# A change to a kernel

A Trainium2 kernel in raw Bass. Each change is traced through the code before it is run; then its result is given, and at the end why.

## The inputs

From the reference program:

~~~python
D_MODEL = 1024
BATCH = 1
SEQ = 512
DEPTH = 2
N_MEM = 256
EPS = 1e-6
SC_WIDTH = D_MODEL // 2
SC_GROUPS = 8
CONV_K = 3
POOL_WIDTH = D_MODEL // 2
POOL_WINDOWS = (2, 4, 8, 16)
POOL_GROUP = POOL_WIDTH // len(POOL_WINDOWS)
EVEN_IN = 3 * SC_WIDTH + POOL_WIDTH
EVEN_MIX = SC_WIDTH + POOL_WIDTH
ML_HEADS = 4
ML_HEAD_DIM = 128
ML_WIDTH = ML_HEADS * ML_HEAD_DIM
ML_CHUNK = 64
MLA_HEADS = 8
QK_NOPE = 64
QK_ROPE = 32
V_DIM = 64
Q_LORA = 384
KV_LORA = 256
MLA_WIDTH = MLA_HEADS * V_DIM
Q_BLOCK = 128
ROPE_THETA = 10000.0
ODD_SIZES = (ML_WIDTH, ML_WIDTH, ML_WIDTH, ML_WIDTH, 2 * ML_HEADS, Q_LORA, KV_LORA, QK_ROPE)
ODD_SPLIT = tuple(int(v) for v in np.cumsum(ODD_SIZES)[:-1])
ODD_IN = sum(ODD_SIZES)
ODD_MIX = ML_WIDTH + MLA_WIDTH
XA_HEADS = 4
XA_HEAD_DIM = 128
XA_WIDTH = XA_HEADS * XA_HEAD_DIM
FFN_HIDDEN = ((8 * D_MODEL + 3 * 256 - 1) // (3 * 256)) * 256
N_EVEN = (DEPTH + 1) // 2
N_ODD = DEPTH // 2
D_MIX = D_MODEL
N_DIRS = 2
DN_HEADS = 4
DN_DK = 128
def setup_inputs(seed=0):
    out = dict(first_inputs(seed))
    for name, value in second_inputs(seed + 1).items():
        if name != "x":
            out[name + "_2"] = value
    return out
def setup_inputs(seed=0):
    import zlib
    import numpy as np
    out = dict(_drawn_inputs(seed))
    spreads = {}
    factors = {'norm_xattn_g': 4.639,
     'mem_norm_g': 3.179,
     'od_q_norm_g': 8.0,
     'od_kv_norm_g': 6.548,
     'ffn1_norm_2': 3.444,
     'dn_norm_2': 19.439,
     'hy_f_freq_2': 8.0,
     'hy_norm_2': 13.217,
     'ffn2_norm_2': 5.882,
     'final_norm_2': 8.42}
    for name, (base, spread) in spreads.items():
        noise = np.random.default_rng([zlib.crc32(name.encode()), seed]).standard_normal(out[name].shape)
        drawn = base * np.exp(spread * noise) if base else spread * noise
        out[name] = __import__('jax').numpy.asarray(drawn.astype(out[name].dtype))
    for name, factor in factors.items():
        out[name] = (out[name] * factor).astype(out[name].dtype)
    return out
~~~

## The kernel

This version passes the check below. Parts that the changes do not touch are left out, as marked.

~~~python
from contextlib import ExitStack
import numpy as np
import concourse.bass as bass
from concourse import mybir
ALU = mybir.AluOpType
ACT = mybir.ActivationFunctionType
AX = mybir.AxisListType
F32 = mybir.dt.float32
F32R = mybir.dt.float32r
P = 128
S = 512
TC = S // P
D = 1024
KD = D // P
M_MEM = 256
# ... lines 16 to 27 left out
    def __init__(self, kind, name="", gain="", src="", dest="", out="", chunks=0, n=0, c0=0, d0=0, k0=0,
                 nb=0, kc=0, upb=1, bpu=1, scale=1.0, layer=0, step=0, half=False, whole=False, first=0, hold=False):
        self.kind, self.name = kind, name
        self.gain = gain
        self.src, self.c0 = src, c0
# ... lines 33 to 37 left out
        self.nb, self.kc, self.upb, self.bpu = nb, kc, upb, bpu
        self.layer, self.step = layer, step
        self.first = first
# ... lines 41 to 44 left out
        self.late = False
def linear(name, nblocks, kc, upb=1, bpu=1, out="fm", **kw):
# ... lines 47 to 59 left out
def schedule():
# ... lines 61 to 91 left out
    stages += [Stage("rms", gain="final2", src="X", c0=0, chunks=0, n=KD)]
    u = b = h = norms = ffns = squares = 0
# ... lines 94 to 100 stand in the diff
        if st.kind in ("norm", "rms"):
            plain += not st.late
            if st.src == "X" and prev is not None and prev.out == "resid":
# ... lines 104 to 106 left out
        st.opens = st.kind == "linear" and prev is not None and prev.late
# ... lines 108 to 111 left out
        elif st.kind not in ("silu_qk", "rope", "net", "prep"):
            scaled = False
        prev = st
        st.next_unit = u
        st.u0, st.b0, st.h0, st.nrm, st.ffn, st.sq0 = u, b, h, norms, ffns, squares
        st.nth = seen.get(st.kind, 0)
# ... lines 118 to 137 left out
    for n, st in enumerate(hyenas):
        st.nrm_hy = n
    for st in stages:
        st.n_blocks = b
        st.last = st.kind == "linear" and st.u0 + st.nu == u
# ... lines 143 to 147 left out
def units_plain(w, kc=None):
    kc = w.shape[0] // P
# ... lines 150 to 163 left out
    for st in stages:
# ... lines 165 to 230 left out
    at, out = 0, {}
# ... lines 232 to 248 left out
    return np.concatenate([vals[k] for k in where], 1)
def param2_columns():
    out, at = {}, 0
# ... lines 252 to 258 left out
def pack_params2(t):
    vals = {"final2": cols_of(t["final_norm_2"])}
    for l in range(2):
        c5, c3 = t["dn_conv_2"][l], t["hy_conv_2"][l]
        rows64 = np.stack([t["hy_f_b1_2"][l], t["hy_f_b2_2"][l], t["hy_f_b3_2"][l], t["hy_f_freq_2"][l]], 1)
        vals.update({
# ... lines 265 to 273 left out
            f"skip{l}": np.concatenate([cols_of(t["hy_skip_2"][l][o]) for o in range(2)], 1),
            f"mlp{l}": np.pad(rows64, ((0, 64), (0, 0)))})
    where, _ = param2_columns()
    return np.concatenate([vals[k] for k in where], 1)
# ... lines 278 to 284 stand in the diff
        at += v.shape[1]
    return where, np.concatenate(list(parts.values()), 1).astype(np.float32)
def hyena_constants():
    f32 = np.float32
    t = np.linspace(0.0, 1.0, S, dtype=f32)[:, None]
    bands = 16
    ang = (f32(2.0 * np.pi / S) * np.arange(S, dtype=f32)[:, None]) * np.linspace(1e-4, bands - 1, bands, dtype=f32)[None]
    ang = ang.astype(np.float64)
    feats = np.concatenate([t, np.cos(ang), -np.sin(ang)], 1).astype(f32)
# ... lines 294 to 302 stand in the diff
    fwd = np.stack([np.cos(a), np.sin(a)], 1)
    tt = np.arange(S).reshape(256, 2).T
    b = w.reshape(2, P).T[:, None, :, None] * tt[None, :, None, :]
    inv = np.stack([np.cos(b), np.sin(b)], 1) / 512
    mats = np.concatenate([fwd.reshape(P, -1), inv.reshape(P, -1)], 1)
# ... lines 308 to 311 left out
def const_columns():
# ... lines 313 to 327 left out
    parts = {"ident": ident, "invcnt": invcnt.reshape(P, -1), "mask": mask, "tri": tri, "rot": rot, "freq": freq[idx % half][:, None]}
    at, where = 0, {}
# ... lines 330 to 333 left out
def build(nc, wall, xT, memT, params, consts, pos, poolw, params2, consts2, feats, decays, mats, filters, out):
# ... lines 335 to 340 left out
    with ctx:
        top = [(nc.sbuf_base + 31) // 32 * 32]
        def place(name, shape, dt=F32, at=None):
            size = 4 * int(np.prod(shape[1:]))
            size = (size + 31) // 32 * 32
            where = top[0] if at is None else at
            if at is None:
                top[0] += size
            assert where + size <= nc.sbuf_usable_end, (name, where + size, nc.sbuf_usable_end)
            return nc.alloc_sbuf_tensor_at(name, shape, dt, offset=where)
        def arena(start):
            at = [start]
            def put(name, shape, dt=F32):
                t = place(name, shape, dt, at=at[0])
                at[0] += (4 * int(np.prod(shape[1:])) + 31) // 32 * 32
                return t
            put.at = at
            return put
        def sem(name):
            return ctx.enter_context(nc.semaphore(name))
        X = place("X", [P, KD, S])
        hh_at = top[0]
        HH = place("HH", [P, KD, S], F32R)
        hl_at = top[0]
        HL = place("HL", [P, KD, S], F32R)
        raw_at = top[0]
        RAW = [place(f"RAW{i}", [P, TILES * P]) for i in range(2)]
        WH = [place(f"WH{i}", [P, TILES * P], F32R) for i in range(2)]
        WL = [place(f"WL{i}", [P, TILES * P], F32R) for i in range(2)]
# ... lines 370 to 375 left out
        T = place("T", [P, 2, S])
        SQ = place("SQ", [P, 2, S])
# ... lines 378 to 380 left out
        put = arena(low)
        HIDH = put("HIDH", [P, KF, S], F32R)
        HIDL = put("HIDL", [P, KF, S], F32R)
        put = arena(low)
# ... lines 385 to 396 left out
        put = arena(low)
# ... lines 398 to 403 left out
        put = arena(low)
# ... lines 405 to 416 left out
        put = arena(put.at[0] - 4 * (2 + 4 + 8 + 8) * S)
# ... lines 418 to 439 left out
        ACC = ctx.enter_context(nc.psum_tensor("ACC", [P, 4, S], F32))
        MIX = ctx.enter_context(nc.psum_tensor("MIX", [P, 4, S], F32))
# ... lines 442 to 451 left out
        h_hi = sem("h_hi")
        h_ready = sem("h_ready")
# ... lines 454 to 456 left out
        sq_ready = sem("sq_ready")
# ... lines 458 to 535 left out
        dn_e1 = sem("dn_e1")
        dn_dg = sem("dn_dg")
        dn_dt = sem("dn_dt")
        dn_kv = sem("dn_kv")
        dn_qe = sem("dn_qe")
        dn_at = sem("dn_at")
        dn_zero = sem("dn_zero")
# ... lines 543 to 560 left out
        dn_o = sem("dn_o")
        dn_oc = sem("dn_oc")
        hy_w = sem("hy_w")
        hy_wo = sem("hy_wo")
        hy_m = sem("hy_m")
        hy_mi = sem("hy_mi")
        hy_lin = sem("hy_lin")
# ... lines 568 to 576 stand in the diff
        hy_zt = sem("hy_zt")
        hy_ztc = sem("hy_ztc")
        hy_a = sem("hy_a")
        hy_y = sem("hy_y")
        hy_z = sem("hy_z")
# ... lines 582 to 611 left out
        pcol2, n_par2 = param2_columns()
# ... lines 613 to 619 stand in the diff
        HY = put("HY", [P, 12, S])
# ... lines 621 to 633 left out
        WMLP = put("WMLP", [64, 192])
# ... lines 635 to 639 left out
        put = arena(hh_at)
        AT = put("AT", [P, 4, 2, TC, P])
        XIT = put("XIT", [P, 2, 4 * TC, P])
        put = arena(raw_at)
        XI = put("XI", [P, 2, 4 * TC, P])
# ... lines 645 to 648 left out
        put = arena(put.at[0] + 4 * 1024)
# ... lines 650 to 654 left out
        blocks_out = nc.dram_tensor("blocks_out", (P, 32, 32), F32).ap()
        put = arena(hy_low)
        FWD = put("FWD", [P, 2, 2, 2, 256])
        INV = put("INV", [P, 2, 2, 2, 256])
# ... lines 659 to 670 stand in the diff
        DEST.update({"DQ": DQ, "DZ": DZ, "HY": HY})
        for n, (at, w) in pcol2.items():
# ... lines 673 to 676 left out
        def _(sp):
            sp.dma_start(X[:], xT).then_inc(x_landed, 16)
            def load(st, i, j):
                n, add = unit_of(st, i, j)
                if not (isinstance(i, int) and n + add < 2):
                    sp.wait_ge(w_hi, n + add - 1)
                    sp.wait_ge(w_lo, n + add - 1)
# ... lines 684 to 690 left out
            for st in stages:
                if st.kind == "delta":
                    L = st.layer
                    for h in range(4):
                        sp.wait_ge(dn_at, 4 * L + h + 1)
# ... lines 696 to 700 left out
                    sp.wait_ge(blocks_sent, 512 * (L + 1))
                    sp.dma_start(BG[0:64], blocks_in[0:64]).then_inc(blocks_landed, 16)
                    sp.dma_start(BA[64:128], blocks_in[64:128]).then_inc(blocks_landed, 16)
# ... lines 704 to 717 stand in the diff
            sp.wait_ge(norm_done, stages[-1].plain + (stages[-1].kind == "rms"))
            sp.dma_start(out, X[:]).then_inc(out_done, 16)
            sp.wait_ge(out_done, 16)
        @block.gpsimd
        def _(pool):
# ... lines 723 to 726 left out
            for st in stages:
# ... lines 728 to 730 left out
                if st.kind == "linear" and st.name == "ffn1_gu":
                    pool.wait_ge(block_done, st.b0)
# ... lines 733 to 770 stand in the diff
                pe.matmul(out_ap, wh, hh, start=first, stop=False)
                pe.matmul(out_ap, wh, hl, start=False, stop=False)
                return pe.matmul(out_ap, wl, hh, start=False, stop=last)
            def pe_linear(st):
# ... lines 775 to 777 left out
                def period(i):
                    upp = 2 * st.upb
                    bpp = 2 * st.bpu
                    for j in in_period(st, i):
# ... lines 782 to 787 left out
                        for q in range(st.upb):
# ... lines 789 to 794 left out
                            if first_block and not tcs:
                                for k in ks:
                                    pe.wait_ge(h_ready, st.hin + k + 1)
                                    for m in range(2):
                                        c0 = (t0 + 2 * k + m) * P
                                        last = three(ACC[:, 2 * pair + m, :], WH[slot][:, c0:c0 + P], WL[slot][:, c0:c0 + P],
                                                     HH[:, k, :], HL[:, k, :], k == 0, k == st.kc - 1)
                            elif tcs:
                                for tc in range(tcs):
                                    if second_block and tc == 2:
                                        late_scale(st.norm)
                                    for k in ks:
                                        if tc == 0 and not st.whole:
                                            pe.wait_ge(h_ready, st.hin + k + 1)
# ... lines 809 to 812 left out
                                        last = three(o, th, tl, wh, wl, k == 0, k == st.kc - 1)
                            else:
                                for m in range(1 if st.half and isinstance(i, int) and i * bpp + j == st.nb - 1 else 2):
                                    if second_block and m == 1:
                                        late_scale(st.norm)
                                    for k in ks:
# ... lines 819 to 823 left out
                                        last = three(ACC[:, 2 * pair + m, 0:width],
# ... lines 825 to 936 left out
            def pe_delta(st):
# ... lines 938 to 951 left out
                def products(h):
                    if h:
                        pe.wait_ge(dn_at, 4 * L + h)
                    for c in range(TC):
                        cs = slice(c * P, c * P + P)
# ... lines 957 to 1034 left out
                def output(p, s):
# ... lines 1036 to 1038 left out
                    if s:
                        for d in range(2):
                            for a in range(2):
                                h, b, cs = 2 * p + a, 2 * d + a, slice(at[d] * P, at[d] * P + P)
# ... lines 1043 to 1045 left out
                    for d in range(2):
                        for a in range(2):
                            h, b, cs = 2 * p + a, 2 * d + a, slice(at[d] * P, at[d] * P + P)
                            mm = pe.matmul(MIX[:, 2 + a, cs], UB[:, b, :], AT[:, h, d, at[d], :], start=(s == 0 and d == 0),
# ... lines 1050 to 1055 stand in the diff
                products(0)
                sums_of_g(2)
                turn(1)
                products(1)
                sums_of_g(3)
# ... lines 1061 to 1067 stand in the diff
                right(0, 1, 0)
                right_turned(0, 0, 0)
# ... lines 1070 to 1122 left out
            def pe_net(st):
                n = 3 * st.layer + st.step
                if st.step == 0:
                    pe.wait_ge(hy_w, 32 * (st.layer + 1))
                    rhs, rows = FEAT[:], 33
                else:
                    pe.wait_ge(hy_sin, n)
                    rhs, rows = T[0:64, 1, :], 64
                pe.matmul(MIX[0:64, 1, :], WMLP[0:rows, 64 * st.step:64 * st.step + 64], rhs, start=True, stop=True)\
# ... lines 1132 to 1165 stand in the diff
                        p, kc = q // 2, q % 2
                        for m in range(4):
                            first = p + 2 * P * kc
# ... lines 1169 to 1175 stand in the diff
                        for m in range(4):
                            for p in range(2):
                                for cs in range(2):
                                    mm = pe.matmul(MIX[:, m, 256 * p:256 * p + 256], ZS[:, fc, 2 * p + cs, m * P:m * P + P],
# ... lines 1180 to 1297 left out
        def _(act):
            step = Steps(act, act_step)
            def split_hi(n, add, i):
                if n >= n_units and isinstance(add, int):
                    return
                act.wait_ge(w_landed[n % 2], add * 8 + 16 * (n // 2 + 1))
                if not (isinstance(i, int) and n + add < 2):
                    act.wait_ge(unit_done, n + add - 1)
                act.activation(WH[n % 2][:], RAW[n % 2][:], ACT.Copy).then_inc(w_hi, 1)
# ... lines 1307 to 1420 left out
            def act_mem_norm(st):
                act.wait_ge(mem_landed, 16)
                act.wait_ge(sq_used, st.sq0)
                for c in range(KD):
                    if c >= 2:
                        act.wait_ge(mem_summed, c - 1)
                    act.activation(SQ[:, c % 2, 0:M_MEM], MEM[:, c, :], ACT.Square).then_inc(mem_squared, 1)
# ... lines 1428 to 1434 left out
            def act_prep(st):
# ... lines 1436 to 1453 left out
                    act.activation(GL[:, 5], GL[:, 2], ACT.Ln, bias=ONES[:, 0:1]).then_inc(dn_ge, 1)
# ... lines 1455 to 1461 stand in the diff
                        a = act.activation(GT[:, 3 + k], GT[:, k], ACT.Exp)
                    a.then_inc(dn_ge, 1)
            def act_delta(st):
# ... lines 1465 to 1467 left out
                def decays(h):
                    o = 4 * L + h
                    sums = ACC[:, 0:2] if h % 2 == 0 else MIX[:, 2:4]
                    act.wait_ge(dn_dg, o + 1)
                    act.activation(DT[:, h], DT[:, h], ACT.Exp).then_inc(dn_dt, 1)
                    if h >= 2:
                        act.wait_ge(dn_qe, o - 1)
                    act.activation(E1[:, h, :], sums[:, 0, :], ACT.Exp)
                    act.activation(T[:, h % 2, :], sums[:, 1, :], ACT.Exp).then_inc(dn_e1, 1)
                def copy_tokens(h):
# ... lines 1478 to 1480 left out
                    act.activation(DQ[:, 4 + h:9 + h:4, :], MIX[:, 0:2, :], ACT.Copy).then_inc(dn_kv, 1)
                def grown_keys(p, a):
                    h = 2 * p + a
                    act.wait_ge(dn_kv, 4 * L + h + 1)
                    act.wait_ge(blocks_solved, L + 1)
                    if p:
                        act.wait_ge(dn_uw, 4 * L + a + 1)
                    for d in range(2):
                        for c in range(TC):
                            k = act.activation(KG[:, a, d, c, :], DQ[:, 4 + h, c * P:c * P + P], ACT.Copy, scale=EG[:, d, c, h:h + 1])
                    k.then_inc(dn_kgd, 1)
                def copy_left(p, a, lev):
                    act.wait_ge(dn_y, 8 * L + 4 * p + 2 * lev + a + 1)
                    act.activation(YS[:, a].rearrange("p d c n -> p d (c n)"), ACC[:, 2 * a:2 * a + 2, :], ACT.Copy).then_inc(dn_yc, 1)
                def copy_keys(p, a):
                    act.wait_ge(dn_uw, 4 * L + 2 * p + a + 1)
                    act.activation(WT[:, 2 * p + a].rearrange("p d c n -> p d (c n)"), ACC[:, 2 * a:2 * a + 2, :], ACT.Copy,
# ... lines 1498 to 1503 stand in the diff
                def copy_out(p):
# ... lines 1505 to 1519 stand in the diff
                copy_keys(0, 1)
# ... lines 1521 to 1536 left out
                for h in range(4):
# ... lines 1538 to 1540 left out
                    act.activation(SQ[:, h % 2, :], DQ[:, 8 + h, :], ACT.Square).then_inc(dn_sq, 1)
# ... lines 1542 to 1544 left out
            def act_net(st):
                if st.step < 2:
                    act.wait_ge(hy_arg, 3 * st.layer + st.step + 1)
# ... lines 1548 to 1565 stand in the diff
                act.activation(COS[:], ANG[:, 3, :], ACT.Sin).then_inc(rope_tables, 1)
            def act_mla(st):
                act.wait_ge(rope_done, 1)
                act.activation(KM[64:96, :, :], SQ[0:32, 0, :].unsqueeze(1).to_broadcast([32, 8, S]), ACT.Copy).then_inc(kr_spread, 1)
# ... lines 1570 to 1585 left out
            def copy_causal(st, h):
                if h >= 2:
                    act.wait_ge(ma_out, h - 1)
                act.activation(MPT[:, 1280 * (h % 2):1280 * (h % 2) + 1280],
                               MIX[:, 0:3, :].rearrange("p a b -> p (a b)")[:, 0:1280], ACT.Copy).then_inc(ma_copied, 1)
# ... lines 1591 to 1614 left out
            def square_head(h):
# ... lines 1616 to 1618 left out
                act.activation(SQ[:, h % 2, :], LU[:, h, :], ACT.Square).then_inc(ml_usq, 1)
# ... lines 1620 to 1626 left out
        def _(v):
            step = Steps(v, dve_step)
            def split_lo(n, add, i):
                v.wait_ge(w_hi, n + add + 1)
                v.tensor_tensor(WL[n % 2][:], RAW[n % 2][:], WH[n % 2][:], ALU.subtract).then_inc(w_lo, 1)
            def dve_linear(st):
                per = {"ffn": 2, "even": 7, "conv5": 14, "conv3": 6}.get(st.out, 0)
                n0 = step.n + st.opens
                scale = RS_OD if st.name[:3] == "od_" else RS[:]
# ... lines 1636 to 1641 stand in the diff
                    for j in in_period(st, i):
# ... lines 1643 to 1652 left out
                        if st.opens and isinstance(i, int) and i == j == 0:
                            v.wait_ge(scale_ready, st.norm.nrm + 1)
# ... lines 1655 to 2020 left out
            def dve_delta(st):
# ... lines 2022 to 2028 left out
                def differences(h):
# ... lines 2030 to 2032 left out
                    v.tensor_tensor(DT[:, h], DT[:, h], negs.unsqueeze(2).to_broadcast([P, 2, TC, P]), ALU.min).then_inc(dn_dg, 1)
                def grown_queries(h):
                    v.wait_ge(dn_e1, 4 * L + h + 1)
                    step(v.tensor_tensor(E1[:, h, :], E1[:, h, :], DQ[:, h, :], ALU.mult))
                    v.tensor_tensor(DQ[:, h, :], DQ[:, h, :], T[:, h % 2, :], ALU.mult).then_inc(dn_qe, 1)
                def matrices(h):
                    v.wait_ge(dn_dt, 4 * L + h + 1)
# ... lines 2040 to 2048 stand in the diff
                        tmp = BT[:, 0:m * n].rearrange("p (m n) -> p m n", m=m)
                        step(v.tensor_tensor(tmp, BA[:, j + 1:32, j:j + 1].to_broadcast([P, m, n]),
                                             BX[:, j:j + 1, 0:n].to_broadcast([P, m, n]), ALU.mult))
                        done = v.tensor_tensor(BX[:, j + 1:32, 0:n], BX[:, j + 1:32, 0:n], tmp, ALU.subtract)
                        if j < 30:
                            step(done)
# ... lines 2055 to 2060 stand in the diff
                        v.transpose(XI[:, 1, m].rearrange("p c n -> p (c n)"), XIT[:, 1, m].rearrange("p c n -> p (c n)")).then_inc(dn_xt, 1)
                def corner(tile, a, h, d, rows, cols):
                    return v.tensor_scalar(tile[rows, d, TC * h:TC * h + TC, cols],
                                           ACC[rows, 2 * a + d, :].rearrange("p (c n) -> p c n", c=TC)[:, :, cols], -1.0, None, ALU.mult)
# ... lines 2065 to 2078 left out
                def keep_last(p, a):
# ... lines 2080 to 2082 left out
                    corner(XIT, a, h, 1, slice(64, 128), slice(0, 64)).then_inc(dn_tc, 1)
                four = lambda ap: ap.rearrange("p (d a n) -> p d a n", d=2, a=2)
                spread = lambda k, p, s: GT[:, k, :, s, 2 * p:2 * p + 2].unsqueeze(3).to_broadcast([P, 2, 2, P])
# ... lines 2086 to 2091 stand in the diff
                        step(v.tensor_tensor(pairs(STE), pairs(ST[:, (s - 1) % 2]), spread(10, p, s), ALU.mult))
# ... lines 2093 to 2106 left out
                v.tensor_tensor(GT[:, 9, 0], BETA[:, 0], ELG[:, 0], ALU.mult)
# ... lines 2108 to 2113 stand in the diff
                keep_right(0, 0)
# ... lines 2115 to 2142 left out
                for h in range(5):
# ... lines 2144 to 2148 left out
                    if h:
                        c = h - 1
                        v.wait_ge(dn_scale, 8 * L + 4 + h)
                        v.wait_ge(h_ready, st.h0 + c - 1)
# ... lines 2153 to 2156 left out
                        v.tensor_tensor(HL[:, c, :], slot, HH[:, c, :], ALU.subtract).then_inc(h_ready, 1)
            def dve_net(st):
# ... lines 2159 to 2165 stand in the diff
                step(v.tensor_scalar(b, a, TURN, ROUND, ALU.mult, ALU.add))
                step(v.tensor_scalar(b, b, ROUND, None, ALU.subtract))
# ... lines 2168 to 2170 left out
                v.tensor_scalar(a, a, PI_IN, -PI_IN, ALU.min, ALU.max).then_inc(hy_arg, 1)
            def dve_hyena(st):
                L = st.layer
                def combine(n, fc, dst):
                    bank = (ACC, MIX)[fc]
                    v.wait_ge(hy_odd, n + fc + 1)
                    v.tensor_tensor(dst[:, fc, 0, :], bank[:, 0, :], T[:, 0, :], ALU.add)
                    v.tensor_tensor(dst[:, fc, 1, :], bank[:, 0, :], T[:, 0, :], ALU.subtract)
                    v.tensor_tensor(dst[:, fc, 2, :], bank[:, 2, :], T[:, 1, :], ALU.add)
                    v.tensor_tensor(dst[:, fc, 3, :], T[:, 1, :], bank[:, 2, :], ALU.subtract).then_inc(hy_spd, 1)
# ... lines 2181 to 2184 left out
                def sines(fc):
                    step(v.tensor_tensor(PT2[:, 0:2, :], ZS[:, fc, 0:2, :], KS[:, fc, 2:4, :], ALU.mult))
                    step(v.tensor_tensor(PT2[:, 2:4, :], ZS[:, fc, 2:4, :], KS[:, fc, 0:2, :], ALU.mult))
                    step(v.tensor_tensor(YT[:, 2:4, :], PT2[:, 0:2, :], PT2[:, 2:4, :], ALU.add))
                    v.tensor_tensor(ZS[:, fc, 0, :], YT[:, 0, :], YT[:, 1, :], ALU.add)
# ... lines 2190 to 2220 stand in the diff
                        z = HY[:, m, :].rearrange("p (t two) -> p t two", two=2)
                        step(v.scalar_tensor_tensor(z, z, par(f"skip{L}", 4 * o + m), y, ALU.mult, ALU.add))
                        v.tensor_tensor(HY[:, m, :], HY[:, m, :], HY[:, 4 + 4 * o + m, :], ALU.mult).then_inc(hy_z, 1)
# ... lines 2224 to 2265 left out
~~~

## The check

Each version is built for the chip and then run in the instruction-level simulator with its race detector on. The run must end, and the outputs must be finite and agree with the reference within bounds. A version can fail by a data race, a semaphore race, a deadlock, NaN or inf, wrong values, a read of memory that it has not written, or a refusal by the build. The simulator fills memory that was never written with NaN and refuses most reads of bytes that still belong to an earlier tile.

## Change 1, to the kernel above

~~~diff
--- before.py
+++ after.py
@@ -94,7 +94,11 @@
     seen = {}
     prev = None
     plain = 0
+    reader = None
     for st in stages:
+        st.reader = reader
+        if st.kind == "norm" and st.src == "X":
+            reader = st
         st.plain = plain
         st.late = st.kind == "norm" and st.src == "X"
         st.own, st.early = st.n, 0
@@ -278,7 +282,10 @@
 def const2_columns():
     i = np.arange(P)
     negs = [np.where(i[None, :] < i[:, None], NEG, 0.0), np.where(i[None, :] > i[:, None], NEG, 0.0)]
-    parts = {"negs": np.concatenate(negs, 1), "triT": i[:, None] >= i[None, :]}
+    slow, fast = np.log(1e-2) / 1.5, np.log(1e-2) / 0.3
+    deltas = np.abs(np.linspace(slow, fast, 512, dtype=np.float32)).astype(np.float64)
+    parts = {"negs": np.concatenate(negs, 1), "triT": i[:, None] >= i[None, :],
+             "grow": np.broadcast_to(np.exp(deltas / (S - 1)), (P, 512))}
     at, where = 0, {}
     for k, v in parts.items():
         where[k] = (at, v.shape[1])
@@ -294,9 +301,7 @@
     slow, fast = np.log(1e-2) / 1.5, np.log(1e-2) / 0.3
     deltas = np.abs(np.linspace(slow, fast, 512, dtype=f32))
     plain = np.exp(-t.astype(np.float64) * deltas)
-    late = np.concatenate([np.zeros((1, 512)), plain[:-1]])
-    dec = np.stack([plain, late], 1).reshape(2, P, 2, 2, 512)
-    dec = dec.transpose(1, 2, 0, 3, 4).reshape(P, 4, 2, 512)
+    dec = plain.reshape(2, P, 2, 512).transpose(1, 2, 0, 3).reshape(P, 4, 512)
     w = 2 * np.pi * (np.arange(256) + 0.5) / 1024
     times = np.arange(S).reshape(2, P, 2).transpose(1, 2, 0)
     a = times[..., None] * w
@@ -568,9 +573,19 @@
         hy_arg = sem("hy_arg")
         hy_sin = sem("hy_sin")
         hy_zero = sem("hy_zero")
-        hy_dec = [sem(f"hy_dec{i}") for i in range(2)]
-        hy_f = sem("hy_f")
-        hy_fd = sem("hy_fd")
+        x_out = sem("x_out")
+        x_back = sem("x_back")
+        kf_dec = sem("kf_dec")
+        kf_w = sem("kf_w")
+        kf_grown = sem("kf_grown")
+        kf_fwd = sem("kf_fwd")
+        kf_f = sem("kf_f")
+        kf_fd = sem("kf_fd")
+        kf_sp = sem("kf_sp")
+        kf_ev = sem("kf_ev")
+        kf_out = [sem(f"kf_out{i}") for i in range(2)]
+        kf_back = [sem(f"kf_back{i}") for i in range(2)]
+        kf_k = sem("kf_k")
         hy_sp = sem("hy_sp")
         hy_odd = sem("hy_odd")
         hy_spd = sem("hy_spd")
@@ -613,7 +628,7 @@
         ccol2, cvals2 = const2_columns()
         PAR2 = place("PAR2", [P, n_par2], at=mem_at)
         CON2 = place("CON2", [P, cvals2.shape[1]], at=mem_at + (4 * n_par2 + 31) // 32 * 32)
-        assert 4 * (n_par2 + cvals2.shape[1]) + 32 < 4 * KD * M_MEM
+        grow = CON2[:, ccol2["grow"][0]:ccol2["grow"][0] + 512]
         negs = CON2[:, ccol2["negs"][0]:ccol2["negs"][0] + 2 * P].rearrange("p (d n) -> p d n", d=2)
         triT = CON2[:, ccol2["triT"][0]:ccol2["triT"][0] + P]
         put = arena(low)
@@ -659,12 +674,21 @@
         KS = put("KS", [P, 2, 4, S])
         ZS = put("ZS", [P, 2, 4, S])
         FS = put("FS", [P, 2, 4, S])
-        WOUT = put("WOUT", [64, 2, S])
         hd_at = mem_at + (4 * n_par2 + 31) // 32 * 32 + 4 * cvals2.shape[1]
-        HD = place("HD", [64, S + 1], at=hd_at)
+        HD = place("HD", [P, S + 1], at=hd_at)
         assert hd_at + 4 * (S + 8) <= mem_at + 4 * KD * M_MEM
         ZT = FS[:, 0]
-        DEC = place("DEC", [P, 2, 2, S], at=hh_at + 4 * 4 * S)
+        x_at = hh_at - 4 * KD * S
+        WF = place("WF", [P, 2, 2, S], at=x_at)
+        DEC = place("DEC", [P, 4, S], at=x_at + 4 * 4 * S)
+        FS0 = place("FS0", [P, 2, 4, S], at=hl_at)
+        FS1 = place("FS1", [P, 4, S], at=raw_at + 4 * 4 * S)
+        FS1A = place("FS1A", [P, 2, S], at=raw_at + 4 * (8 + 6) * S)
+        FS1B = place("FS1B", [P, 2, S], at=raw_at + 4 * (8 + 8 + 2) * S)
+        FWK = place("FWK", [P, 2, 2, 2, 256], at=raw_at + 4 * (8 + 8 + 4) * S)
+        KR = [place(f"KR{o}", [P, 2, 4, S], at=raw_at + 4 * 8 * o * S) for o in range(2)]
+        x_kept = nc.dram_tensor("x_kept", (P, KD, S), F32).ap()
+        spectra = nc.dram_tensor("spectra", (2, P, 2, 4, S), F32).ap()
         PT2 = place("PT2", [P, 4, S], at=hh_at + 4 * 4 * S)
         YT = place("YT", [P, 4, S], at=hl_at + 4 * 4 * S)
         FEAT = place("FEAT", [33, S], at=(nc.sbuf_usable_end - 4 * S) // 32 * 32)
@@ -704,14 +728,15 @@
                     sp.wait_ge(blocks_solved, L + 1)
                     sp.dma_start(blocks_out, BX[:]).then_inc(solved_sent, 16)
                     sp.wait_ge(solved_sent, 16 * (L + 1))
-                    sp.wait_ge(dn_zero, 2 * L + 2)
+                    sp.wait_ge(dn_zero, 3 * L + 3)
                     for p in range(2):
                         for b in range(4):
                             rows = slice(32 * b, 32 * b + 32)
                             for d, dst in ((0, XI), (1, XIT)):
                                 src = blocks_out.rearrange("(d b p m) r x -> d b p r m x", d=2, b=4, p=2)[d, b, p]
                                 sp.dma_start(dst[rows, d, 8 * p:8 * p + 8, rows], src).then_inc(solved_landed[p], 16)
-                    sp.wait_ge(dn_o, 2 * L + 2)
+                if st.kind == "hyena":
+                    sp.wait_ge(kf_k, 2 * st.layer + 2)
                 if st.kind == "linear":
                     periods(sp, st, lambda i: [load(st, i, j) for j in range(len(in_period(st, i)) * st.upb // st.bpu)])
             sp.wait_ge(block_done, n_blocks)
@@ -733,38 +758,49 @@
                     pool.dma_start(PAR2[:], params2).then_inc(par2_landed, 16)
                     pool.dma_start(CON2[:], consts2).then_inc(par2_landed, 16)
                 if st.kind == "delta":
+                    l = st.layer
                     pool.wait_ge(block_done, st.b0)
+                    pool.dma_start(FWK[:].rearrange("p a b c d -> p (a b c d)"), mats[:, 0:2048]).then_inc(kf_fwd, 16)
+                    pool.wait_ge(kf_grown, 2 * l + 2)
                     pool.memset(BX[:], 0.0)
-                    pool.memset(XI[:, 0], 0.0)
-                    pool.memset(XIT[:, 1], 0.0).then_inc(dn_zero, 1)
-                    pool.wait_ge(dn_zero, 2 * st.layer + 1)
+                    pool.memset(XI[:, 0], 0.0).then_inc(dn_zero, 1)
+                    pool.wait_ge(dn_zero, 3 * l + 1)
                     pool.memset(BX[:].rearrange("p r x -> p (r x)")[:, 0:1024:33], 1.0).then_inc(dn_zero, 1)
-                    wout = filters[st.layer][:, 192:].rearrange("p (b o n) -> p o b n", b=2, o=2)
-                    pool.wait_ge(hy_arg, 3 * st.layer + 3)
-                    pool.wait_ge(dn_o, 2 * st.layer + 2)
-                    pool.dma_start(WOUT[:], wout[:, 0]).then_inc(hy_wo, 16)
+                    pool.wait_ge(kf_fd, 8 * l + 8)
+                    pool.dma_start(X[:], x_kept).then_inc(x_back, 16)
+                    for n in range(8):
+                        o, fc, i = n // 4, n // 2 % 2, n % 2
+                        if n == 4:
+                            pool.wait_ge(kf_sp, 4 * l + 2)
+                            pool.memset(XIT[:, 1], 0.0).then_inc(dn_zero, 1)
+                        pool.wait_ge(kf_ev, 8 * l + n + 1)
+                        pool.dma_start(spectra[o, :, fc, 2 * i:2 * i + 2], (SQ, T)[i][:]).then_inc(kf_out[i], 16)
+                    pool.wait_ge(dn_o, 2 * l + 2)
+                    pool.dma_start(FWD[:].rearrange("p a b c d -> p (a b c d)"), mats[:, 0:2048]).then_inc(hy_m, 16)
+                    for i in range(2):
+                        pool.wait_ge(kf_out[i], 64 * (l + 1))
+                    pool.dma_start(KR[0][:], spectra[0]).then_inc(kf_back[0], 16)
+                    pool.dma_start(INV[:].rearrange("p a b c d -> p (a b c d)"), mats[:, 2048:4096]).then_inc(hy_mi, 16)
+                    pool.dma_start(KR[1][:], spectra[1]).then_inc(kf_back[1], 16)
                 if st.kind == "net" and st.step == 0:
+                    l = st.layer
                     pool.wait_ge(block_done, st.b0 - 6)
-                    pool.dma_start(WMLP[:], filters[st.layer][:, 0:192]).then_inc(hy_w, 16)
+                    pool.dma_start(WMLP[:], filters[l][:, 0:192]).then_inc(hy_w, 16)
                     pool.dma_start(FEAT[:], feats).then_inc(hy_w, 16)
-                if st.kind == "hyena":
-                    l = st.layer
-                    pool.wait_ge(h_ready, st.h0)
-                    wout = filters[l][:, 192:].rearrange("p (b o n) -> p o b n", b=2, o=2)
-                    for o in range(2):
-                        if o:
-                            pool.wait_ge(hy_f, 8 * l + 4)
-                            pool.dma_start(WOUT[:], wout[:, 1]).then_inc(hy_wo, 16)
-                        for q in range(4):
-                            n = 8 * l + 4 * o + q
-                            if q < 2 and n >= 4:
-                                pool.wait_ge(hy_z, 8 * l + 4 * o)
-                            if q >= 2:
-                                pool.wait_ge(hy_fd, n - 1)
-                            pool.dma_start(DEC[:, q % 2], decays[:, q]).then_inc(hy_dec[q % 2], 16)
-                            if n % 8 == 1:
-                                pool.dma_start(FWD[:].rearrange("p a b c d -> p (a b c d)"), mats[:, 0:2048]).then_inc(hy_m, 16)
-                                pool.dma_start(INV[:].rearrange("p a b c d -> p (a b c d)"), mats[:, 2048:4096]).then_inc(hy_mi, 16)
+                    pool.dma_start(x_kept, X[:]).then_inc(x_out, 16)
+                    pool.wait_ge(x_out, 16 * (l + 1))
+                    pool.wait_ge(h_ready, st.reader.h0 + KD)
+                    pool.wait_ge(sq_ready, st.reader.sq0 + KD)
+                    wout = filters[l][:, 192:].rearrange("p (b o n) -> p b o n", b=2, o=2)
+                    pool.dma_start(DEC[:], decays).then_inc(kf_dec, 16)
+                    for k in range(2):
+                        pool.dma_start(WF[0:64, :, k, :], wout[:, 0]).then_inc(kf_w, 16)
+                    pool.dma_start(WF[64:P, :, 0, :], wout[:, 1]).then_inc(kf_w, 16)
+                    pool.wait_ge(kf_w, 48 * (l + 1))
+                    pool.tensor_tensor(WF[64:P, :, 0, :], WF[64:P, :, 0, :], grow[64:P].unsqueeze(1).to_broadcast([64, 2, S]), ALU.mult)\
+                        .then_inc(kf_grown, 1)
+                    pool.wait_ge(kf_grown, 2 * l + 1)
+                    pool.tensor_scalar(WF[64:P, :, 1, :], WF[64:P, :, 0, :], -1.0, None, ALU.mult).then_inc(kf_grown, 1)
         @block.tensor
         def _(pe):
             def three(out_ap, wh, wl, hh, hl, first, last):
@@ -1050,6 +1086,36 @@
                                            stop=(s == TC - 1), skip_group_check=True)
                     if s == TC - 1:
                         mm.then_inc(dn_o, 1)
+                def filters_made(o, q):
+                    p, kc = q // 2, q % 2
+                    bank = (ACC[:, 0:2], MIX[:, 2:4], MIX[:, 0:2], ACC[:, 2:4])[q]
+                    if o:
+                        pe.wait_ge(kf_fd, 8 * L + q + 1)
+                    elif q < 2:
+                        pe.wait_ge(dn_e1, 4 * L + 3 + q)
+                        pe.wait_ge(dn_dg, 4 * L + 3 + q)
+                    elif q == 2:
+                        pe.wait_ge(dn_kv, 4 * L + 4)
+                    else:
+                        pe.wait_ge(dn_at, 4 * L + 4)
+                    first = 1 + p + 2 * P * kc
+                    for k in range(2):
+                        mm = pe.matmul(bank[:, k, :], HD[:, first:first + 2 * P - 1:2], WF[:, o, k, :], start=True, stop=True)
+                    mm.then_inc(kf_f, 1)
+                def filter_spectrum(o, fc):
+                    bank = (ACC, MIX)[fc]
+                    if o == 0:
+                        pe.wait_ge(kf_fd, 8 * L + 8)
+                    else:
+                        pe.wait_ge(kf_ev, 8 * L + 2 + 2 * fc)
+                    for cs in range(2):
+                        for p in range(2):
+                            for kc in range(2):
+                                q = 2 * p + kc
+                                src = FS0[:, cs, q, :] if o == 0 else FS1[:, q, :] if cs == 0 else (FS1A, FS1B)[q // 2][:, q % 2, :]
+                                mm = pe.matmul(bank[:, 2 * cs + p, :], FWK[:, cs, p, kc, fc * P:fc * P + P], src,
+                                               start=(kc == 0), stop=(kc == 1))
+                    mm.then_inc(kf_sp, 1)
                 sums_of_g(0)
                 sums_of_g(1)
                 turn(0)
@@ -1061,7 +1127,20 @@
                 turn(2)
                 products(2)
                 turn(3)
+                pe.wait_ge(hy_sin, 3 * L + 3)
+                pe.wait_ge(hy_zero, L + 1)
+                pe.wait_ge(kf_grown, 2 * L + 2)
+                filters_made(0, 0)
                 products(3)
+                for q in (1, 2, 3):
+                    filters_made(0, q)
+                for q in range(4):
+                    filters_made(1, q)
+                pe.wait_ge(kf_fwd, 16 * (L + 1))
+                for o in range(2):
+                    for fc in range(2):
+                        filter_spectrum(o, fc)
+                pe.wait_ge(kf_ev, 8 * L + 8)
                 left(0, 0, 0)
                 left(0, 1, 0)
                 right(0, 0, 0)
@@ -1132,34 +1211,16 @@
                     .then_inc(hy_lin, 1)
             def pe_hyena(st):
                 L = st.layer
-                pe.wait_ge(hy_sin, 3 * L + 3)
-                pe.wait_ge(hy_zero, L + 1)
-                def spectrum(n, a, b):
+                def spectrum(n):
                     for fc, bank in ((0, ACC), (1, MIX)):
-                        for cs, src in ((0, a), (1, b)):
+                        for cs in range(2):
                             for p in range(2):
                                 for kc in range(2):
                                     mm = pe.matmul(bank[:, 2 * cs + p, :], FWD[:, cs, p, kc, fc * P:fc * P + P],
-                                                   src[:, 2 * p + kc, :], start=(kc == 0), stop=(kc == 1))
+                                                   ZT[:, 2 * p + kc, :], start=(kc == 0), stop=(kc == 1))
                         mm.then_inc(hy_sp, 1)
                 for o in range(2):
                     n = 2 * L + o
-                    pe.wait_ge(hy_wo, 16 * (n + 1))
-                    for q in range(4):
-                        p, kc = q // 2, q % 2
-                        if q >= 2 or o:
-                            pe.wait_ge(hy_fd, 4 * n + q - 1 if q >= 2 else 4 * n)
-                        if q < 2 and o:
-                            pe.wait_ge(hy_spd, 4 * n)
-                        for back in range(2):
-                            first = 1 - back + p + 2 * P * kc
-                            mm = pe.matmul(ACC[:, 2 * (q % 2) + back, :], HD[:, first:first + 2 * P - 1:2],
-                                           WOUT[:, back, :], start=True, stop=True)
-                        mm.then_inc(hy_f, 1)
-                    pe.wait_ge(hy_fd, 4 * n + 4)
-                    pe.wait_ge(hy_m, 16 * (L + 1))
-                    spectrum(2 * n, FS[:, 0], FS[:, 1])
-                    pe.wait_ge(hy_spd, 4 * n + 2)
                     if o:
                         pe.wait_ge(hy_z, 8 * L + 4)
                     for q in range(4):
@@ -1169,7 +1230,8 @@
                             mm = pe.transpose(ACC[:, q, m * P:m * P + P], HY[:, m, first:first + 2 * P - 1:2], ident)
                     mm.then_inc(hy_zt, 1)
                     pe.wait_ge(hy_ztc, n + 1)
-                    spectrum(2 * n + 1, ZT, ZT)
+                    pe.wait_ge(hy_m, 16 * (L + 1))
+                    spectrum(n)
                     pe.wait_ge(hy_mi, 16 * (L + 1))
                     for fc in range(2):
                         pe.wait_ge(hy_a, 2 * n + fc + 1)
@@ -1455,7 +1517,8 @@
                 if st.step == 4:
                     act.activation(DQ[:, 8:12, :], DQ[:, 8:12, :], ACT.Silu).then_inc(silu_done, 1)
                     act.wait_ge(hy_arg, 3 * L + 3)
-                    act.activation(HD[:, 1:], T[0:64, 0, :], ACT.Sin).then_inc(hy_sin, 1)
+                    act.activation(HD[0:64, 1:], T[0:64, 0, :], ACT.Sin)
+                    act.activation(HD[64:P, 2:], T[0:64, 0, 0:S - 1], ACT.Sin).then_inc(hy_sin, 1)
                 if st.step == 5:
                     act.wait_ge(dn_gc, 2 * L + 2)
                     for k in range(3):
@@ -1498,6 +1561,8 @@
                                    scale=-1.0).then_inc(dn_wt, 1)
                 def copy_values(p, s):
                     act.wait_ge(dn_u, 8 * L + 4 * p + s + 1)
+                    if p == s == 0:
+                        act.wait_ge(kf_out[0], 64 * (L + 1))
                     if s < TC - 1:
                         act.wait_ge(dn_ube, 6 * L + 3 * p + s + 1)
                     act.activation(SQ[:, 0, :], MIX[:, 0, :], ACT.Copy).then_inc(dn_ub, 1)
@@ -1505,15 +1570,26 @@
                     act.wait_ge(dn_o, 2 * L + p + 1)
                     for a in range(2):
                         act.activation(DQ[:, 8 + 2 * p + a, :], MIX[:, 2 + a, :], ACT.Copy).then_inc(dn_oc, 1)
+                def keep_spectrum(o, fc):
+                    act.wait_ge(kf_sp, 4 * L + 2 * o + fc + 1)
+                    for i in range(2):
+                        if o or fc:
+                            act.wait_ge(kf_out[i], 64 * L + 16 * (2 * o + fc))
+                        act.activation((SQ, T)[i][:], (ACC, MIX)[fc][:, 2 * i:2 * i + 2, :], ACT.Copy).then_inc(kf_ev, 1)
                 decays(0)
                 for h in range(4):
                     if h < 3:
                         decays(h + 1)
                     copy_tokens(h)
+                act.wait_ge(dn_qe, 4 * L + 4)
+                keep_spectrum(0, 0)
+                keep_spectrum(0, 1)
+                keep_spectrum(1, 0)
                 grown_keys(0, 0)
-                grown_keys(0, 1)
+                keep_spectrum(1, 1)
                 copy_left(0, 0, 0)
                 copy_left(0, 1, 0)
+                grown_keys(0, 1)
                 copy_left(0, 0, 1)
                 copy_left(0, 1, 1)
                 copy_keys(0, 0)
@@ -1548,18 +1624,16 @@
                     act.activation(T[0:64, 1, :], T[0:64, 0, :], ACT.Sin).then_inc(hy_sin, 1)
             def act_hyena(st):
                 L = st.layer
-                split_hi(st.next_unit, 0, 0)
                 for o in range(2):
                     n = 2 * L + o
-                    for k in range(2):
-                        for fc, bank in ((0, ACC), (1, MIX)):
-                            act.wait_ge(hy_sp, 4 * n + 2 * k + fc + 1)
-                            if 4 * n + 2 * k + fc > 0:
-                                act.wait_ge(hy_spd, 4 * n + 2 * k + fc)
-                            act.activation(T[:], bank[:, 1:4:2, :], ACT.Copy).then_inc(hy_odd, 1)
-                        if k == 0:
-                            act.wait_ge(hy_zt, n + 1)
-                            act.activation(ZT, ACC[:], ACT.Copy).then_inc(hy_ztc, 1)
+                    act.wait_ge(hy_zt, n + 1)
+                    act.activation(ZT, ACC[:], ACT.Copy).then_inc(hy_ztc, 1)
+                    for fc, bank in ((0, ACC), (1, MIX)):
+                        act.wait_ge(hy_sp, 2 * n + fc + 1)
+                        if 2 * n + fc:
+                            act.wait_ge(hy_spd, 2 * n + fc)
+                        act.activation(T[:], bank[:, 1:4:2, :], ACT.Copy).then_inc(hy_odd, 1)
+                split_hi(st.next_unit, 0, 0)
             def act_rope(st):
                 act.wait_ge(angle_ready, 1)
                 act.activation(SIN[:], ANG[:, 2, :], ACT.Sin)
@@ -1636,6 +1710,8 @@
                 scale2 = scale.unsqueeze(1).to_broadcast([P, 2, S])
                 if st.name == "od_in":
                     v.wait_ge(rope_tables, 1)
+                if st.name[0] == "b" and st.name[2:] == "out":
+                    v.wait_ge(x_back, 16 * (int(st.name[1]) + 1))
                 def period(i):
                     if not (st.opens and isinstance(i, int) and i == 0):
                         step.n = i * per + n0
@@ -2040,9 +2116,17 @@
                     v.wait_ge(dn_kq, 4 * L + h + 1)
                     step(v.tensor_tensor(AT[:, h], DT[:, h], kq[:, :, 0, :].unsqueeze(1).to_broadcast([P, 2, TC, P]), ALU.mult))
                     v.tensor_tensor(DT[:, h], DT[:, h], kq[:, :, 1, :].unsqueeze(1).to_broadcast([P, 2, TC, P]), ALU.mult).then_inc(dn_at, 1)
+                def decayed_filters(o, q):
+                    bank = (ACC[:, 0:2], MIX[:, 2:4], MIX[:, 0:2], ACC[:, 2:4])[q]
+                    v.wait_ge(kf_f, 8 * L + 4 * o + q + 1)
+                    if o == 0:
+                        v.tensor_tensor(FS0[:, :, q, :], bank, DEC[:, q:q + 1, :].to_broadcast([P, 2, S]), ALU.mult).then_inc(kf_fd, 1)
+                    else:
+                        v.tensor_tensor(FS1[:, q, :], bank[:, 0, :], DEC[:, q, :], ALU.mult)
+                        v.tensor_tensor((FS1A, FS1B)[q // 2][:, q % 2, :], bank[:, 1, :], DEC[:, q, :], ALU.mult).then_inc(kf_fd, 1)
                 def solve_blocks():
                     v.wait_ge(blocks_landed, 32 * (L + 1))
-                    v.wait_ge(dn_zero, 2 * L + 2)
+                    v.wait_ge(dn_zero, 3 * L + 2)
                     step(v.tensor_copy(BA[0:64], BG[0:64].rearrange("p r x -> p x r")))
                     for j in range(31):
                         m, n = 31 - j, j + 1
@@ -2055,6 +2139,7 @@
                     done.then_inc(blocks_solved, 1)
                 def turn_blocks(p):
                     v.wait_ge(solved_landed[p], 128 * (L + 1))
+                    v.wait_ge(kf_sp, 4 * L + 4)
                     for h in (2 * p, 2 * p + 1):
                         m = slice(TC * h, TC * h + TC)
                         v.transpose(XIT[:, 0, m].rearrange("p c n -> p (c n)"), XI[:, 0, m].rearrange("p c n -> p (c n)"))
@@ -2086,6 +2171,9 @@
                 pairs = lambda ap: ap.rearrange("p (d a) n -> p d a n", d=2)
                 def decayed_values(p, s):
                     v.wait_ge(dn_u, 8 * L + 4 * p + s + 1)
+                    if p == s == 0:
+                        for i in range(2):
+                            v.wait_ge(kf_out[i], 64 * (L + 1))
                     v.tensor_tensor(pairs(UBE), four(MIX[:, 0, :]), spread(9, p, s), ALU.mult).then_inc(dn_ube, 1)
                 def next_state(p, s):
                     if s:
@@ -2108,6 +2196,11 @@
                 v.tensor_tensor(GT[:, 9, 1], BETA[:, 1, ::-1], ELG[:, 1, ::-1], ALU.mult)
                 v.tensor_copy(GT[:, 10, 0], EL[:, 0])
                 step(v.tensor_copy(GT[:, 10, 1], EL[:, 1, ::-1]))
+                v.wait_ge(kf_dec, 16 * (L + 1))
+                for q in range(4):
+                    decayed_filters(0, q)
+                for q in range(4):
+                    decayed_filters(1, q)
                 solve_blocks()
                 turn_blocks(0)
                 turn_blocks(1)
@@ -2159,7 +2252,7 @@
                 L, i = st.layer, st.step
                 p0 = pcol[f"mlp{L}"][0]
                 if i == 0:
-                    v.memset(HD[:, 0:1], 0.0).then_inc(hy_zero, 1)
+                    v.memset(HD[64:P, 1:2], 0.0).then_inc(hy_zero, 1)
                 v.wait_ge(hy_lin, 3 * L + i + 1)
                 a, b = T[0:64, 0, :], T[0:64, 1, :]
                 step(v.tensor_scalar(a, MIX[0:64, 1, :], PAR2[0:64, p0 + i:p0 + i + 1], PAR2[0:64, p0 + 3:p0 + 4], ALU.add, ALU.mult))
@@ -2190,31 +2283,32 @@
                     v.tensor_tensor(ZS[:, fc, 1, :], YT[:, 2, :], YT[:, 3, :], ALU.subtract)
                     v.tensor_tensor(ZS[:, fc, 2, :], YT[:, 0, :], YT[:, 1, :], ALU.subtract)
                     v.tensor_tensor(ZS[:, fc, 3, :], YT[:, 2, :], YT[:, 3, :], ALU.add).then_inc(hy_a, 1)
+                def filter_spectrum(o):
+                    v.wait_ge(kf_back[o], 16 * (L + 1))
+                    for fc in range(2):
+                        k, r = KS[:, fc], KR[o][:, fc]
+                        v.tensor_tensor(k[:, 0:3:2, :], r[:, 0:3:2, :], r[:, 1:4:2, :], ALU.add)
+                        v.tensor_tensor(k[:, 1, :], r[:, 0, :], r[:, 1, :], ALU.subtract)
+                        last = v.tensor_tensor(k[:, 3, :], r[:, 3, :], r[:, 2, :], ALU.subtract)
+                    last.then_inc(kf_k, 1)
+                filter_spectrum(0)
                 for o in range(2):
                     n = 2 * L + o
-                    for q in range(4):
-                        v.wait_ge(hy_f, 4 * n + q + 1)
-                        v.wait_ge(hy_dec[q % 2], 16 * (2 * n + q // 2 + 1))
-                        a, b = SQ[:, 0, :], SQ[:, 1, :]
-                        step(v.tensor_tensor(a, ACC[:, 2 * (q % 2), :], DEC[:, q % 2, 0, :], ALU.mult))
-                        step(v.tensor_tensor(b, ACC[:, 2 * (q % 2) + 1, :], DEC[:, q % 2, 1, :], ALU.mult))
-                        v.tensor_tensor(FS[:, 0, q, :], a, b, ALU.add)
-                        v.tensor_tensor(FS[:, 1, q, :], a, b, ALU.subtract).then_inc(hy_fd, 1)
-                        v.wait_ge(hy_fd, 4 * n + q + 1)
-                    if o == 0:
-                        split_lo(st.next_unit, 0, 0)
-                    combine(4 * n, 0, KS)
-                    combine(4 * n, 1, KS)
-                    combine(4 * n + 2, 0, ZS)
-                    v.wait_ge(hy_spd, 4 * n + 3)
+                    combine(2 * n, 0, ZS)
+                    v.wait_ge(hy_spd, 2 * n + 1)
+                    v.wait_ge(kf_k, n + 1)
                     cosines(0)
-                    combine(4 * n + 2, 1, ZS)
-                    v.wait_ge(hy_spd, 4 * n + 4)
+                    combine(2 * n, 1, ZS)
+                    v.wait_ge(hy_spd, 2 * n + 2)
                     sines(0)
                     v.wait_ge(hy_a, 2 * n + 1)
                     cosines(1)
                     sines(1)
                     v.wait_ge(hy_a, 2 * n + 2)
+                    if o == 0:
+                        filter_spectrum(1)
+                    else:
+                        split_lo(st.next_unit, 0, 0)
                     for m in range(4):
                         v.wait_ge(hy_y, 4 * n + m + 1)
                         y = MIX[:, m, :].rearrange("p (two t) -> p t two", two=2)
~~~

### Trace

1. Hunks in order.
   - `schedule` gains `st.reader`, the last norm over X.
   - `CON2` gains `grow` (512 columns). `decays` becomes `[P,4,512]`.
   - Semaphores `hy_dec`, `hy_f` and `hy_fd` go; `x_out`, `x_back` and the `kf_*` set come.
   - `HD` spans 128 partitions. `WF` and `DEC` lie over X. `FS0` lies at `hl_at`; `FS1`, `FS1A`, `FS1B`, `FWK` and `KR` lie over the RAW/WH/WL range.
   - SP: `dn_zero` target 3L+3; the `dn_o` wait goes and a `kf_k` wait comes at hyena.
   - Pool: X is saved and restored, filters are prepared, spectra are stored and reloaded.
   - PE: filters and their spectra run inside delta; the hyena keeps only the data spectrum.
   - ACT: `HD` shifted copy, `keep_spectrum`, a new order in delta and hyena.
   - DVE: `decayed_filters`, `filter_spectrum` from `KR`, an `x_back` wait.

2. Filter algebra. Old: FS = h(t)·w0·plain(t) ± h(t-1)·w1·plain(t-1). plain(t-1) = plain(t)·exp(delta/(S-1)), which is `grow`. `WF[64:P,:,0]` is w1·grow and k=1 negates it. `HD[64:P, 2:]` takes 511 columns from `T[0:64,0,0:S-1]`, and column 1 is zeroed. The first PE slice starts at 1; the last is 258 to 512 by 2, 128 elements inside 513. Column 0 is never read. `dec` index q = 2p+kc matches `first = 1 + p + 256*kc`. The values agree.

3. X save. Is X overwritten while read? `x_out` is waited, then the reader's `h_ready` and `sq_ready`, before DMAs into `WF` and `DEC`. WF takes 4 rows of S and DEC 4, exactly the 8 of X. The restore waits `kf_fd, 8*l+8`, after every read of DEC and, through `kf_f`, of WF. The residual reader waits `x_back` if the stage name fits `st.name[2:] == "out"`; the names are left out.

4. `kf_w` takes three DMAs and is waited at its full 48, so no partial count is used. Pool's multiply then waits for all three, and the negation waits `kf_grown` 2l+1. Whether `CON2` is ordered before Pool's read rests on unseen `par2_landed` waits.

5. PSUM in `filters_made(0, q)`. q=0 uses ACC 0:2 after `dn_e1` 4L+3 (head 2 sums read). q=1 uses MIX 2:4 after 4L+4. q=2 uses MIX 0:2 after `dn_kv` 4L+4. q=3 uses ACC 2:4 after `dn_at` 4L+4. For o=1 each bank waits its own `kf_fd`. Spectra (0,0) and (0,1) wait `kf_fd` 8L+8; (1,0) and (1,1) wait `kf_ev` 8L+2 and 8L+4. Each is freed by its own reader.

6. Cycle hunt. ACT `keep_spectrum(0,1)` needs `kf_out` 64L+16, issued by Pool at n=0 and 1. At n=4 Pool waits `kf_sp` 4l+2, which PE posts without Pool. ACT then waits `blocks_solved` in `grown_keys(0, 0)`; DVE reaches `solve_blocks` after its eighth `kf_fd`, needing only `dn_zero` 3L+2, posted before the XIT memset. PE waits `kf_ev` 8L+8 before `left`, after `keep_spectrum(1,1)`. No cycle appears in the printed lines.

7. Overlays. `XIT` is exactly `hl_at`, the bytes of `FS0`; its half 1 is cleared after `kf_sp` 4l+2, and half 0 is written by `turn_blocks` after 4L+4. `FS1` is `XI[:,1]`, also written after 4L+4. `FS1A`, `FS1B` and `FWK` lie beside tiles whose places are left out.

8. SQ and T in delta. The spectrum DMAs read `(SQ, T)[i]`; each rewrite waits that index's `kf_out`, with one DMA in flight per semaphore. `keep_spectrum(0,0)` follows `dn_qe` 4L+4, DVE's last read of T as exponentials. `copy_values` and `decayed_values` wait for all 64. These accesses are ordered.

9. Removed waits at the hyena start. Formerly PE ran `hy_f` matmuls, DVE answered `hy_fd` only after finishing its preceding output-norm stage, and PE waited `hy_fd, 4*n + 4` before any spectrum. ACT's first write of T therefore followed DVE's norm work. Pool's `h_ready, st.h0` wait also went. What stands in their place?

10. New chain, n=0. PE transposes HY into ACC and posts `hy_zt`; ACT copies ZT and posts `hy_ztc`; PE waits that and `hy_m`; ACT waits `hy_sp` 1 and executes `act.activation(T[:], bank[:, 1:4:2, :], ACT.Copy)`. The guard `if 2 * n + fc` skips `hy_spd` at 0. `hy_m` follows Pool's `dn_o` wait and names no DVE norm work. At L=1 the guard asks `hy_spd` 4, met in layer 0. Nothing printed here waits for DVE's output norm.

11. Is T still in use by DVE then? Its loop `for h in range(5)` handles chunk c = h-1, waits `dn_scale` and `h_ready, st.h0 + c - 1`, and ends with `HL[:, c, :], slot, HH[:, c, :]`. The `h_ready` wait means chunk c-2 is finished before `slot` is reused, a two-slot buffer. SQ's two slots are held by ACT's squares, so T with its two slots is the natural one, though its definition is left out. For c=3, DVE reads the slot, it seems after ACT's last scale, while ACT has moved on to the ZT copy. Engines run separately and synchronise only by semaphores, per the Trainium skill's architecture page. ACT's T write and DVE's last slot read would be unordered in both layers.

12. Same gap elsewhere. ACT writes ZT, at the end of the hyena arena, without any DVE wait; the earlier contents of those bytes are not shown. MIX is rewritten by `spectrum` only after `hy_ztc`, behind ACT's own `copy_out`, so that read is covered by ACT's strict FIFO.

13. SP and `KR`. Loads over RAW wait `kf_k` 2L+2, after DVE read both KR tiles. ACT's `split_hi` comes after its copies and DVE's `split_lo` at o=1 follows `w_hi`; the copies ACT needs first depend on `hy_spd` 2n+1, already posted. This closes.

14. Weighing. The filter values, bank reuse and semaphore order inside delta hold. The weak point is the removed `hy_fd` barrier: ACT's first hyena writes of T and ZT no longer follow DVE's output-norm stage. Given the two-slot evidence, the forecast is a data race on T, with moderate confidence since `slot` is unseen.

Verdict before the run: it fails with a data race (chance of passing: 42 in 100).

### Result

The version failed with a data race.

~~~text
RaceCondition: Single-core race (core 0)
WRITE(T_63) without proper synchronization with prior op READ(T_63) which is DVE instruction #1468, but this WRITE is only synchronized with DVE instructions through #1467.
Prior Instruction I-18067 : DVE TensorTensor wait:S[h_hi]>=113 out=[dt.float32r@HL_51_set+1536:[[4096, 128], [1, 512]]] in=[dt.float32@T_63_set:[[1024, 128], [1, 512]], dt.float32r@HH_50_set+1536:[[4096, 128], [1, 512]]] op=AluOpType.subtract  update:S[h_ready]++1
Current Instruction I-14778 : ACT Activation wait:S[hy_sp]>=1 out=[dt.float32@T_63_set:[[1024, 128], [1, 1024]]] in=[dt.float32@ACC_set+512:[[2048, 128], [1024, 2], [1, 512]], 0, 1, 0] func=ActivationFunctionType.Copy  update:S[hy_odd]++1
~~~

## Trying a fix

Step 11 found it: ACT's write of T at hy_sp 1 is ordered through DVE #1467, not #1468, the chunk-3 subtract into HL+1536. A wait on that subtract's h_ready increment, placed before ACT's hyena copies, orders T and also step 12's ZT write.

~~~diff
--- before.py
+++ after.py
@@ -1624,4 +1624,5 @@
                     act.activation(T[0:64, 1, :], T[0:64, 0, :], ACT.Sin).then_inc(hy_sin, 1)
             def act_hyena(st):
+                act.wait_ge(h_ready, st.h0)
                 L = st.layer
                 for o in range(2):
~~~

The removed Pool line waited for the same count, so `st.h0` at the hyena likely includes all four chunks of the delta stage. DVE posts them needing nothing from ACT's hyena, so no cycle arises. Later increments by DVE follow the counted ones. The residual risk is a fault that the first one hid: an overlay of `KS`, `KR` or `INV`, or the `x_back` test, which rests on stage names left out. Chance of passing: 77 in 100.

The patched version passed the check.

The run confirms that the printed wait covers chunk 3's read of T and closes no cycle; a chip did not run it. It is a cure. ACT's first ZT copy now also waits for all four output-norm chunks. That `st.h0` includes them was a guess at left-out lines; the pass supports it. The wait's effect on the ZT bytes alone was not tested.

## Why change 1 failed

The deciding rule is in the Trainium skill's architecture overview: engines are ordered only by semaphores, and unsynchronised access to one memory is a real hazard. Before the change PE waited `hy_fd, 4*n + 4` before the first spectrum. DVE posts `hy_fd` later in its queue than the subtract, so `hy_sp` carried the order. A chip could be harmed if DVE lags behind the spectrum matmuls (not run).

The trace in hindsight. Steps 9 to 11 decided it: the lost `hy_fd` order, the unguarded first T copy, and the chunk 3 read of `slot`. Step 11 inferred that `slot` lies in T, and step 14 admits it is unseen; the message confirms it. "ACT's last scale" in step 11 is wrong: by the message DVE's subtract waits for `h_hi`, which ACT posts with its copy into HH.

Step 6 errs at "needing only `dn_zero` 3L+2": `solve_blocks` also has `v.wait_ge(blocks_landed, 32 * (L + 1))`, fed by SP after `blocks_sent` 512(L+1). Its "which PE posts without Pool" is false too: before the spectra PE waits `kf_grown` and `kf_fwd`, which Pool's instructions post. Pool issues those earlier in its queue than its wait on `kf_sp`, so they close no cycle.

On step 12's ZT doubt, the message names only T, although ACT's ZT copy comes before the reported write in its queue; in the patched version the wait stands before the ZT copy too. The passing run settles in the simulator that the semaphore chain does not hang and that the `x_back` and `CON2` doubts of steps 3 and 4 do no harm.

To carry over. When a change removes a producer and consumer handshake from the head of a stage, follow each buffer that the stage writes back to its last reads and writes on other engines, and find the remaining chain of waits that covers them. A guard such as `if 2 * n + fc` leaves the first trip to rely on that outside chain alone, and so does a guard whose count earlier trips have already met, as in layer 1 here.
